# A change to a kernel

A Trainium2 kernel in Tile for eight cores. Each change is traced through the code before it is run; then its result is given, and at the end why.

## The inputs

From the reference program:

~~~python
D_MODEL = 1024
BATCH = 1
SEQ = 1024
DEPTH = 1
GRID_W = 64
N_HEADS = 8
HEAD_DIM = 64
ATTN_W = N_HEADS * HEAD_DIM
NA_WIN_H = 8
NA_WIN_W = 16
SSM_W = 512
SSM_GROUP = 16
SSM_GROUPS = SSM_W // SSM_GROUP
SSM_STATE = 64
N_DIR = 2
DT_MIN = 1e-3
DT_MAX = 1e-1
LAMBDA_RE_MAX = -1e-4
N_BRANCH = 2
IN_COLS = 3 * ATTN_W + SSM_W + N_BRANCH * D_MODEL
D_FF = 2816
PLE_DIM = 256
RMS_EPS = 1e-6
kernel_name = "hybrid_natten_s5_macaron_block"
~~~

The reference program's inputs, by name, type and shape, before any split over the cores:

~~~text
x: bfloat16 [1, 1024, 1024]
p: bfloat16 [1, 1, 1024, 256]
ffn1_norm: bfloat16 [1, 1024]
ffn1_w_gate: bfloat16 [1, 1024, 2816]
ffn1_w_up: bfloat16 [1, 1024, 2816]
ffn1_w_down: bfloat16 [1, 2816, 1024]
mix_norm: bfloat16 [1, 1024]
w_in: bfloat16 [1, 1024, 4096]
na_rpb: bfloat16 [1, 8, 15, 31]
ssm_lam_re: bfloat16 [1, 2, 32, 64]
ssm_lam_im: bfloat16 [1, 2, 32, 64]
ssm_log_dt: bfloat16 [1, 2, 32]
ssm_b_re: bfloat16 [1, 2, 32, 64, 16]
ssm_b_im: bfloat16 [1, 2, 32, 64, 16]
ssm_c_re: bfloat16 [1, 2, 32, 16, 64]
ssm_c_im: bfloat16 [1, 2, 32, 16, 64]
ssm_d: bfloat16 [1, 512]
ssm_glu_w: bfloat16 [1, 512, 512]
ssm_glu_b: bfloat16 [1, 512]
w_attn_out: bfloat16 [1, 512, 1024]
w_ssm_out: bfloat16 [1, 512, 1024]
w_out: bfloat16 [1, 1024, 1024]
ffn2_norm: bfloat16 [1, 1024]
ffn2_w_gate: bfloat16 [1, 1024, 2816]
ffn2_w_up: bfloat16 [1, 1024, 2816]
ffn2_w_down: bfloat16 [1, 2816, 1024]
ple_norm: bfloat16 [1, 1024]
ple_w_gate: bfloat16 [1, 1024, 1024]
ple_w_proj: bfloat16 [1, 256, 1024]
final_norm: bfloat16 [1024]
~~~

## The kernel

This version passes the check below. Parts that the changes do not touch are left out, as marked.

~~~python
import math
import ml_dtypes
import numpy as np
from concourse import bass, mybir
from concourse.libnrt import (
    PhysicalAddress,
    get_dma_mask_from_physical,
    logical_to_physical_core_id,
)
BF = mybir.dt.bfloat16
FH = mybir.dt.float16
F32 = mybir.dt.float32
# ... lines 13 to 18 left out
GROUPS = [list(range(8))]
NODE = 128
D = 1024
FT = 11
EPS = 1e-6
# ... lines 24 to 56 left out
def fl(t):
    return t.rearrange("p a b -> p (a b)")
class K:
    def __init__(self, tc, ins, outs):
        self.tc, self.nc, self.ins, self.out = tc, tc.nc, ins, outs[0]
    def pair_send(self, dst, src):
        tc = self.tc
        with tc.collective(replica_groups=GROUPS, shared_outs=[dst], sems=1,
                           alternate_barrier_sems=True) as cc:
            for arm in tc.SwitchCoreId([ET.Pool], n=NODE):
                ps = arm.pa.phys
                peer = PhysicalAddress.from_phys(ps ^ 1)
                cc.remote_dma(
                    dst, src, remote_sem=cc.sems[0], pid=peer.pnc, routing_id=peer.rid,
# ... lines 71 to 114 stand in the diff
        lo, hi = self.PARTS[i]
        if i == 0:
            self.ss = self.small.tile([128, 3], F32, name=f"ss_{name}")
            self.ms = self.small.tile([128, 3], F32, name=f"ms_{name}")
            self.junk = self.work.tile([128, D], BF, name="junk", tag="junk")
        ss, ms = self.ss, self.ms
        nc.scalar.activation(self.junk[:, lo:hi], h[:, lo:hi], AF.Square, accum_out=ss[:, i:i + 1],
                             scale=1.0 / 32)
        if i == 0:
            nc.gpsimd.tensor_scalar(ms[:, 0:1], ss[:, 0:1], EPS, None, ALU.add)
        else:
            nc.gpsimd.tensor_tensor(ms[:, i:i + 1], ss[:, i:i + 1], ms[:, i - 1:i], ALU.add)
    def rstd(self, ms, name):
# ... lines 128 to 150 stand in the diff
            self.nc.tensor.matmul(ps[:], lhsT=self.ident, rhs=self.cons[:], start=True, stop=True)
    CHUNKS = ((0, 2), (2, 4), (4, 6), (6, 8), (8, 11))
    def load_gu(self, f, chunks, gate=None):
        nc = self.nc
        g = self.ins[f + "_w_gate"][0].rearrange("(k p) c -> p k c", p=128)
        u = self.ins[f + "_w_up"][0].rearrange("(k p) c -> p k c", p=128)
        gu = {}
        for a, b in chunks:
            n, off = (b - a) * 128, 4096 * a
            for j, src in ((0, g), (1, u)):
                t = self.arA.tile([128, 8, n], BF, name=f"{f}_{j}_{a}", offset=off + 16 * n * j)
                if gate is not None:
                    gate(t[:, 0, 0:1])
                nc.sync.dma_start(out=t[:], in_=src[:, :, a * 128:b * 128])
# ... lines 165 to 176 left out
    def ffn(self, gu, wd, xT, recv, own=None, hooks={}, tail=None):
# ... lines 178 to 200 left out
        for f, ps in early:
# ... lines 202 to 204 left out
        for f in range(len(early), FT):
            ps = new(f)
# ... lines 207 to 210 left out
        send = self.work.tile([128, D], BF, name="send", tag="send")
# ... lines 212 to 214 left out
        for n in range(2):
            ns = slice(n * 512, n * 512 + 512)
# ... lines 217 to 223 left out
    def pieces(self, name, emit=None):
        tiles = []
        for i, (lo, hi) in enumerate(self.PARTS):
            t = (self.ps_b, self.ps_b, self.ps_a)[i].tile([128, hi - lo], F32, name=f"{name}{i}", tag="bba"[i])
            tiles.append(t)
            if emit:
                emit(t[:], lo, hi)
        return tiles
    def finish_ffn(self, ps, recv, res, name, after_recv=None):
        nc = self.nc
        xr = self.work.tile([128, D], F32, name="xr", tag="xr")
        nc.vector.scalar_tensor_tensor(xr[:], recv[:], 0.5, res, ALU.mult, ALU.add)
        if after_recv:
            after_recv(xr[:, 0:1])
        h = self.keep.tile([128, D], F32, name=name, tag="h", bufs=2)
        for i, (lo, hi) in enumerate(self.PARTS):
            nc.vector.scalar_tensor_tensor(h[:, lo:hi], ps[i][:], 0.5, xr[:, lo:hi], ALU.mult, ALU.add)
            self.rms_piece(h, i, name)
        return h, self.rstd(self.ms[:, 2:3], name)
# ... lines 243 to 255 stand in the diff
        dn = sp.tile([4, 16], BF, name="dn")
        G.dma_start(out=dn[:], in_=ins["ssm_d"][0].rearrange("(g i) -> g i", i=16))
        self.ssm_raw = (lamraw, ldt, craw, bnat, dn)
    def tmp(self, shape=(128, 8), dt=F32):
        self.n_tmp += 1
        return self.ssm.tile(list(shape), dt, name=f"sp{self.n_tmp}")
    def reduce_angle(self, a, shape, out=None):
        V, T = self.nc.vector, self.tmp
        u = T(shape) if out is None else out[0]
        V.tensor_scalar(u[:], a[:], 1.0 / TWO_PI, MAGIC, ALU.mult, ALU.add)
        V.tensor_scalar(u[:], u[:], MAGIC, None, ALU.subtract)
        r = T(shape) if out is None else out[1]
        src = a
        for c in (C1, C2, C3):
            V.scalar_tensor_tensor(r[:], u[:], -c, src[:], ALU.mult, ALU.add)
            src = r
        V.tensor_scalar(r[:], r[:], 3.1415925, -3.1415925, ALU.min, ALU.max)
        return r
    def ssm_prepare(self):
        nc, keep, sp, T = self.nc, self.keep, self.ssm, self.tmp
        V, G, idb = nc.vector, nc.gpsimd, self.ident
        self.n_tmp = 0
        lamraw, ldt, craw, bnat, dn = self.ssm_raw
# ... lines 279 to 290 left out
        G.tensor_copy(Y1b[:], Y1[:])
# ... lines 292 to 294 left out
        nc.scalar.activation(dt[:], ldt[:], AF.Exp)
# ... lines 296 to 300 left out
        nc.scalar.activation(mag[:], ld[:], AF.Exp)
        nc.scalar.activation(mag8[:], ld[:], AF.Exp, scale=8.0)
        r1 = self.reduce_angle(ang, (128, 8))
        th8 = T()
        V.tensor_scalar(th8[:], r1[:], 8.0, None, ALU.mult)
# ... lines 306 to 311 stand in the diff
        swap = sp.tile([128, 2, 64], BF, name="swapm")
        V.tensor_copy(swap[:, 0, :], idb[:, 64:128])
        V.tensor_copy(swap[:, 1, :], idb[:, 0:64])
        P = T((128, 2, 9, 8))
        V.memset(P[:, 0, 0, :], 1.0)
# ... lines 317 to 319 left out
        V.tensor_scalar(cos[:], sh2[:], -2.0, 1.0, ALU.mult, ALU.add)
        V.tensor_tensor(P[:, 0, 1, :], cos[:], mag[:], ALU.mult)
        V.tensor_tensor(P[:, 1, 1, :], sin[:], mag[:], ALU.mult)
        def cmul(dst_re, dst_im, ar, ai, br, bi, shape):
# ... lines 324 to 328 left out
            V.tensor_tensor(dst_re, t1[:], t2[:], ALU.subtract)
            V.tensor_tensor(dst_im, t3[:], t4[:], ALU.add)
        for m in (1, 2, 4):
            sl, lo = slice(m + 1, 2 * m + 1), slice(1, m + 1)
            bc = lambda q: P[:, q, m, :].unsqueeze(1).to_broadcast([128, m, 8])
            cmul(P[:, 0, sl, :], P[:, 1, sl, :], P[:, 0, lo, :], P[:, 1, lo, :], bc(0), bc(1),
                 (128, m, 8))
        A8 = keep.tile([128, 8, 128], F32, name="A8", tag="A8")
        nc.scalar.copy(A8[:], mag8[:].unsqueeze(2).to_broadcast([128, 8, 128]))
        V.memset(A8[:, :, 0:1], 0.0)
# ... lines 339 to 344 stand in the diff
        cT, dcol = sp.tile([128, 128], BF, name="cT"), sp.tile([128, 4], F32, name="dcol")
        V.tensor_copy(cT[:], tcx[:, 0, :])
        V.tensor_copy(dcol[:], tcx[:, 1, 0:4])
        l2, l2b, inv = T(), T(), T()
        V.tensor_tensor(l2[:], lre[:], lre[:], ALU.mult)
        V.tensor_tensor(l2b[:], lim, lim, ALU.mult)
        V.tensor_tensor(l2[:], l2[:], l2b[:], ALU.add)
        V.reciprocal(inv[:], l2[:])
        pm1, limn, cr, ci = T(), T(), T(), T()
        V.tensor_scalar(pm1[:], P[:, 0, 1, :], -1.0, None, ALU.add)
        V.tensor_scalar(limn[:], lim, -1.0, None, ALU.mult)
        cmul(cr[:], ci[:], pm1[:], P[:, 1, 1, :], lre[:], limn[:], (128, 8))
# ... lines 357 to 363 stand in the diff
        X2 = sp.tile([128, 8, 16], F32, name="X2")
        Y2 = sp.tile([128, 8, 16], F32, name="Y2")
        V.tensor_scalar(fl(X1[:]), cT[:], self.sgn_pm[:], None, ALU.mult)
        V.tensor_scalar(fl(X2[:]), sw[:, 0, :], -1.0, None, ALU.mult)
        V.tensor_scalar(fl(Y2[:]), sw[:, 1, :], self.sgn_mp[:], None, ALU.mult)
        b16 = lambda t: t.unsqueeze(2).to_broadcast([128, 8, 16])
# ... lines 370 to 375 left out
        BB1 = lin(Y1, cr, Y2, ci, ALU.add)
        yield
        BB2 = lin(Y2, cr, Y1, ci, ALU.subtract)
# ... lines 379 to 385 left out
        VB = sp.tile([128, 8, 8, 16], BF, name="VB")
# ... lines 387 to 417 left out
        yield
# ... lines 419 to 423 left out
        CM1 = keep.tile([128, 8, 8, 16], BF, name="CM1")
        CM2 = keep.tile([128, 8, 8, 16], BF, name="CM2")
        for CM, CL in ((CM1, CL1), (CM2, CL2)):
            G.tensor_copy(CM[:, 0:4], CL[:, 0:4, 1:9, :])
            G.tensor_copy(CM[:, 4:8], CL[:, 4:8, 1:9, :][:, :, ::-1])
        yield
        CSb = keep.tile([128, 2, 8, 128], BF, name="CSb")
        nc.scalar.activation(CSb[:, 1], pr[:], AF.Sin)
        nc.scalar.activation(rn[:], pr[:], AF.Sin, scale=0.5)
# ... lines 433 to 438 stand in the diff
            for s in range(8):
                nc.tensor.matmul(tz[:, g, s * 16:128], lhsT=Z[:, g, 112 - 16 * s:240 - 16 * s],
                                 rhs=CL1[:, g, 0:8 - s, :], start=s == 0, stop=False)
# ... lines 442 to 452 stand in the diff
            V.scalar_tensor_tensor(TZ[:, g, :], idb, dcol[:, g:g + 1], tz[:, g, :], ALU.mult, ALU.add)
        nc.scalar.copy(VM[:], tv[:])
        V.tensor_copy(VMS[:, :, 0:64], tv[:, :, 64:128])
        V.tensor_scalar(VMS[:, :, 64:128], tv[:, :, 0:64], -1.0, None, ALU.mult)
        yield
    def run(self):
        tc, nc, ins = self.tc, self.nc, self.ins
        from contextlib import ExitStack
        with ExitStack() as st:
            pool = lambda name, bufs=1, **kw: st.enter_context(tc.tile_pool(name=name, bufs=bufs, **kw))
            self.keep = keep = pool("keep")
            self.small = small = pool("small")
            self.work = work = pool("work")
            self.arW = arW = pool("arW")
            self.arA, self.arB = arA, arB = pool("arA"), pool("arB")
            PS = bass.MemoryType.PSUM
            self.ps_a = ps_a = pool("psa", 2, space=PS)
            self.ps_b = ps_b = pool("psb", 2, space=PS)
            self.ps_t = ps_t = pool("pst", 2, space=PS)
            st.enter_context(tc.manual_schedule(engines={ET.PE, ET.DVE, ET.Activation, ET.SP}))
            ssm_pool = tc.tile_pool(name="ssm", bufs=1)
            self.ssm = ssm_pool.__enter__()
# ... lines 475 to 481 stand in the diff
            nc.sync.dma_start(out=xo[:, 1, :], in_=ins["x"][0][bass.ds(128 - own_, 128), :])
            gu1 = self.load_gu("ffn1", self.CHUNKS[:1])
            g1raw = work.tile([8, 128], BF, name="g1raw")
            A.dma_start(out=g1raw[:], in_=ins["ffn1_norm"][0].rearrange("(k p) -> k p", p=128))
            self.ssm_load(A, G)
            gu1 |= self.load_gu("ffn1", self.CHUNKS[1:])
            wd1 = self.load_down("ffn1")
            win = ins["w_in"][0].rearrange("(k p) c -> p k c", p=128)
            wq = arW.tile([128, 8, 4, 64], BF, name="wq", offset=32768)
            for j, base in enumerate((0, 512, 1536, 1024)):
                nc.sync.dma_start(out=wq[:, :, j, :], in_=win[:, :, bass.ds(pid * 64 + base, 64)])
            wgt = [arW.tile([128, 8, 512], BF, name=f"wgt{n}", offset=8192 * n) for n in range(4)]
            def load_gates(ns):
                for n in ns:
                    nc.sync.dma_start(out=wgt[n][:], in_=win[:, :, 2048 + n * 512:2048 + (n + 1) * 512])
            load_gates((0, 1))
            self.ident = idb = cons[:, 0:128]
            self.identh = idh = keep.tile([128, 128], FH, name="identh")
            V.tensor_copy(idh[:], idb)
            self.mhalf = small.tile([128, 1], F32, name="mhalf")
            V.memset(self.mhalf[:], -0.5)
            self.sgn_pm = small.tile([128, 1], F32, name="sgn_pm")
            self.sgn_mp = small.tile([128, 1], F32, name="sgn_mp")
# ... lines 505 to 517 stand in the diff
            rx = []
            for s in range(2):
                A.activation(junk[:, 0:512], xo[:, s, 0:512], AF.Square, accum_out=sx[:, s:s + 1], scale=1.0 / 32)
                V.tensor_tensor_reduce(junk2[:, 0:512], xo[:, s, 512:1024], xo[:, s, 512:1024], 1.0 / D, EPS,
# ... lines 522 to 538 stand in the diff
            def other_gains():
                tgo = ps_t.tile([128, 28], BF, name="tgo", tag="tp")
                P_.transpose(tgo[:], graw[:], idb[0:28, 0:28])
                V.tensor_copy(gains[:], tgo[:])
                V.tensor_scalar(hglub[:], gains[:, 24:28], 0.5, None, ALU.mult)
            next(prep)
            next(prep)
            TE = keep.tile([128, 16, 64], BF, name="TE", tag="TE")
            BT = keep.tile([128, 9, 64], BF, name="BT")
            def bias_table():
                tr = ps_t.tile([31, 16], BF, name="trpb", tag="tp")
                P_.transpose(tr[:, 0:15], rpb[:], idb[0:15, 0:15])
                rpbT = work.tile([31, 15], BF, name="rpbT", tag="rpbT")
                V.tensor_copy(rpbT[:], tr[:, 0:15])
                return rpbT
            def bias_table2(rpbT):
                tb = ps_b.tile([128, 64, 16], F32, name="tbias", tag="b")
                for kc in range(64):
                    P_.matmul(tb[:, kc, 0:15], lhsT=cons[0:31, 192 + 63 - kc:192 + 191 - kc],
                              rhs=rpbT[:], start=True, stop=True)
                for hp, d0 in ((slice(0, 64), 0), (slice(64, 128), 1)):
                    mk = cons[hp, 128:192].unsqueeze(1).to_broadcast([64, 15, 64])
                    V.tensor_tensor(TE[hp, d0:d0 + 15, :], tb[hp, :, 0:15].rearrange("p k d -> p d k"),
                                    mk, ALU.add)
                G.memset(BT[0:64, 8, :], -1e30)
                G.memset(BT[64:128, 0, :], -1e30)
                G.tensor_copy(BT[0:64, 0:8, :], TE[0:64, 3:11, :])
# ... lines 566 to 583 stand in the diff
            uall = [arB.tile([128, 8, 4, 128], FH, name=f"uall{i}", offset=8192 * i) for i in range(2)]
            with tc.collective(replica_groups=GROUPS, shared_outs=[u[:] for u in uall], sems=2,
                               alternate_barrier_sems=True) as cc:
                ns_ = [cc.remote_dma_broadcast_einops(
                    uall[i][:].rearrange("p r k t -> p r (k t)"), fl(uT[:, 4 * i:4 * i + 4]),
                    remote_sem=cc.sems[i], repeat="R p f -> S p R f") for i in range(2)]
# ... lines 590 to 604 stand in the diff
            sP = arB.tile([64, 8, 128], BF, name="sP", offset=20480)
            U = keep.tile([128, 4, 128], BF, name="U")
            def gate_u(ap):
                G.tensor_copy(ap, uall[1][:, 0, 0, 0:1])
            def load_k(name, kt, cols, tag, gate):
                t = late.tile([128, kt, cols], BF, name=name, tag=tag)
                gate(t[:, 0, 0:1])
                nc.sync.dma_start(out=t[:], in_=ins[name][0].rearrange("(k p) c -> p k c", p=128))
                return t
            wglu = load_k("ssm_glu_w", 4, 512, "wglu", gate_u)
            wao = load_k("w_attn_out", 4, D, "wao", gate_u)
            pj = [ps_b.tile([128, 2, 512], F32, name=f"pj{j}", tag="b") for j in range(2)]
            def project(j, half):
                for n in range(2):
                    for k in range(4 * half, 4 * half + 4):
                        P_.matmul(pj[j][:, n, :], lhsT=wq[:, k, 2 * j:2 * j + 2, :],
                                  rhs=uall[half][:, 4 * n:4 * n + 4, k % 4, :],
                                  start=k == 0, stop=k == 7)
# ... lines 623 to 639 stand in the diff
            va = keep.tile([128, 8, 64], FH, name="va")
            geo, live = {}, {}
            for b in range(8):
                rs = min(max(2 * b - 4, 0), 8)
                geo[b] = (2 <= b <= 5, rs, 7 + rs - 2 * b)
            def scores(b):
                inner, rs, dr0 = geo[b]
                nk = 576 if inner else 512
                bias = fl(BT[:]) if inner else fl(TE[:])[:, dr0 * 64:dr0 * 64 + 512]
                S = ps_b.tile([128, D], F32, name="S", tag="b")
                for lo, hi in ((0, 512), (512, nk)):
                    if lo < hi:
                        P_.matmul(S[:, lo:hi], lhsT=qT[0:64, b * 128:(b + 1) * 128],
                                  rhs=kT[:, rs * 64 + lo:rs * 64 + hi], start=True, stop=False)
                        P_.matmul(S[:, lo:hi], lhsT=idb, rhs=bias[:, lo:hi], start=False, stop=True)
                mx = small.tile([128, 1], F32, name="mx", bufs=3)
# ... lines 656 to 660 left out
            def flip_p(b):
                inner = geo[b][0]
                P, sm = live[b]
                tp = ps_t.tile([128, 5, 128], FH, name="tpP", tag="tp")
# ... lines 665 to 674 left out
            def values(b):
                inner, rs, _ = geo[b]
# ... lines 677 to 681 left out
                if inner:
                    P_.matmul(O[:], lhsT=PT[0:64, 4, :], rhs=va[0:64, rs // 2 + 4, :],
                              start=False, stop=True)
                V.tensor_scalar(att[:, b, :], O[:], rc[:], None, ALU.mult)
            def transpose_v():
                tv = ps_t.tile([128, 8, 64], FH, name="tpv2", tag="tp")
                for j in range(8):
                    P_.transpose(tv[:, j, :], vT[64:128, j * 128:(j + 1) * 128], idh[64:128, 64:128])
                V.tensor_copy(va[:], tv[:])
            Ur = keep.tile([128, 4, 128], BF, name="Ur")
            vin = [arW.tile([128, 8, 128], F32, name="vin0", offset=25408),
                   work.tile([128, 8, 128], F32, name="vin1", tag="xr")]
            XX = [arW.tile([128, 8, 129], BF, name=f"XX{i}", offset=21248 + 2080 * i) for i in range(2)]
            zz = work.tile([128, 8, 128], F32, name="zz", tag="hT")
# ... lines 696 to 710 stand in the diff
            def unrotate(h):
                hs = slice(4 * h, 4 * h + 4)
                for q, eng in ((0, V), (1, G)):
                    o = XX[q][:, 0:4, 1:129] if h == 0 else XX[q][:, 4:8, 0:128][:, :, ::-1]
                    eng.tensor_tensor(o, zz[:, hs], CS[:, q, hs], ALU.mult)
            def ssm_out():
                Y = ps_a.tile([128, 4, 8, 16], F32, name="Y", tag="a")
                for g in range(4):
                    yo = fl(Y[:, g])
                    P_.matmul(yo, lhsT=U[:, g, :], rhs=TZ[:, g, :], start=True, stop=False)
                    for X, CM in ((XX[0], CM1), (XX[1], CM2)):
                        P_.matmul(yo, lhsT=X[:, g, 0:128], rhs=CM[:, g], start=False, stop=False)
# ... lines 723 to 729 stand in the diff
            G.tensor_copy(Ur[:], U[:, :, ::-1])
            def gate_s(ap):
                G.tensor_copy(ap, Ur[:, 0, 0:1])
            wso = load_k("w_ssm_out", 4, D, "wso", gate_s)
            wout = load_k("w_out", 8, D, "wout", gate_s)
            gu2 = self.load_gu("ffn2", self.CHUNKS[:2])
# ... lines 736 to 753 stand in the diff
                values(b)
            attr = arB.tile([128, 8, 64], BF, name="attr", offset=20480)
            yr = arB.tile([128, 8, 64], BF, name="yr", offset=21504)
            with tc.collective(replica_groups=GROUPS, shared_outs=[yr[:], attr[:]], sems=2,
                               alternate_barrier_sems=True) as cc:
                ny = cc.remote_dma_broadcast_einops(yr[:], gy[:], remote_sem=cc.sems[0],
                                                    rearrange="R (S c) t e -> S (c t) R e")
                na = cc.remote_dma_broadcast_einops(attr[:], att[:], remote_sem=cc.sems[1],
                                                    rearrange="R P S F -> S P R F")
                cc.wait_inc(cc.sems[0], ny, acquire=[yr[:]])
                cc.wait_inc(cc.sems[1], na, acquire=[attr[:]])
            four = work.tile([128, 4, 4, 128], BF, name="four", tag="hT")
            aT, yT, hy, y2 = (four[:, i] for i in range(4))
            gates(1)
            tY = ps_t.tile([128, 4, 128], BF, name="tY", tag="tp")
            for k in range(4):
                P_.transpose(tY[:, k, :], fl(yr[:])[:, k * 128:(k + 1) * 128], idb)
            V.tensor_copy(yT, tY[:])
            A.mul(hy, tY[:], 0.5)
            tA = ps_t.tile([128, 4, 128], BF, name="tA", tag="tp")
            for k in range(4):
                P_.transpose(tA[:, k, :], fl(attr[:])[:, k * 128:(k + 1) * 128], idb)
            V.tensor_copy(aT, tA[:])
            def gate_dma(ap):
                G.tensor_copy(ap, aT[:, 0, 0:1])
            gu2 |= self.load_gu("ffn2", self.CHUNKS[2:], gate_dma)
            zt = work.tile([128, 4, 128], F32, name="zt", tag="junk")
            glp = ps_a.tile([128, 4, 128], F32, name="gl", tag="a")
            for c in range(4):
                for k in range(4):
                    P_.matmul(glp[:, c, :], lhsT=wglu[:, k, c * 128:(c + 1) * 128], rhs=yT[:, k, :],
# ... lines 785 to 790 stand in the diff
            for src_, w, pp in ((aT, wao, (pa[:, 0:4], pa[:, 4:8])), (y2, wso, pb)):
                for c in range(8):
                    for k in range(4):
                        P_.matmul(pp[c // 4][:, c % 4, :], lhsT=w[:, k, c * 128:(c + 1) * 128], rhs=src_[:, k, :],
                                  start=k == 0, stop=k == 3)
            ma = work.tile([128, 8, 128], BF, name="ma", tag="hs")
            mb = work.tile([128, 8, 128], BF, name="mb", tag="send")
            mT = work.tile([128, 8, 128], BF, name="mT", tag="uT")
            hv = [slice(0, 4), slice(4, 8)]
            for h in hv:
                V.scalar_tensor_tensor(ma[:, h], tg[:, h], 1.0, pa[:, h], ALU.add, ALU.mult)
            for i, h in enumerate(hv):
                V.scalar_tensor_tensor(mb[:, h], tg[:, 8 + 4 * i:12 + 4 * i], 1.0, pb[i][:],
                                       ALU.add, ALU.mult)
                V.tensor_tensor(mT[:, h], ma[:, h], mb[:, h], ALU.add)
            po = self.pieces("po")
            h2 = keep.tile([128, D], F32, name="h2", tag="h", bufs=2)
            for ks in (range(0, 4), range(4, 8)):
                for (lo, hi), o in zip(self.PARTS, po):
                    for k in ks:
                        P_.matmul(o[:], lhsT=mT[:, k, :], rhs=wout[:, k, lo:hi], start=k == 0, stop=k == 7)
            self.warm(6)
            for i, (lo, hi) in enumerate(self.PARTS):
                V.scalar_tensor_tensor(h2[:, lo:hi], po[i][:], 0.5, h1[:, lo:hi], ALU.mult, ALU.add)
                self.rms_piece(h2, i, "f2")
# ... lines 816 to 822 stand in the diff
            wpg = arW.tile([128, 8, D], BF, name="wpg", offset=0)
            wgv = ins["ple_w_gate"][0].rearrange("(k p) c -> p k c", p=128)
            for n in range(2):
                nc.sync.dma_start(out=wpg[:, :, n * 512:(n + 1) * 512], in_=wgv[:, :, n * 512:(n + 1) * 512])
            wpp = late.tile([128, 4, D], BF, name="wpp", tag="wao")
            nc.sync.dma_start(out=wpp[:, 0:2, :], in_=ins["ple_w_proj"][0].rearrange("(k p) c -> p k c", p=128))
            fng = keep.tile([128, D], BF, name="fng", tag="TE")
            nc.sync.dma_start(out=fng[:], in_=ins["final_norm"][:].partition_broadcast(128))
            recv2 = keep.tile([128, D], BF, name="recv2", tag="recv")
            pT = work.tile([128, 2, 128], BF, name="pT")
            ppS = keep.tile([128, D], F32, name="ppS", tag="A8")
            def token_p():
                tpp = ps_t.tile([128, 2, 128], BF, name="tpp", tag="tp")
                for k in range(2):
                    P_.transpose(tpp[:, k, :], pt[:, k * 128:(k + 1) * 128], idb)
                A.copy(pT[:], tpp[:])
            def project_p():
                for n in range(2):
                    ns = slice(n * 512, n * 512 + 512)
                    pp = ps_t.tile([128, 512], F32, name="pproj", tag="tp")
                    for k in range(2):
                        P_.matmul(pp[:], lhsT=pT[:, k, :], rhs=wpp[:, k, ns], start=k == 0, stop=k == 1)
                    A.mul(ppS[:, ns], pp[:], 0.5)
            ps = self.ffn(gu2, wd2, x2T, recv2, own=x2o, hooks={8: token_p}, tail=project_p)
# ... lines 847 to 856 stand in the diff
            quarters = [slice(256 * i, 256 * i + 256) for i in range(4)]
            pg = [(ps_a, ps_b)[i % 2].tile([128, 256], F32, name=f"pgate{i}", tag="ab"[i % 2]) for i in range(4)]
            for i, ns in enumerate(quarters):
                for k in range(8):
                    P_.matmul(pg[i][:], lhsT=uP[:, k, :], rhs=wpg[:, k, ns], start=k == 0, stop=k == 7)
# ... lines 862 to 878 stand in the diff
~~~

## The check

Each version is built for the chip and then run in the instruction-level simulator with its race detector on. The run must end, and the outputs must be finite and agree with the reference within bounds. A version can fail by a data race, a semaphore race, a deadlock, NaN or inf, wrong values, a read of memory that it has not written, or a refusal by the build. The simulator fills memory that was never written with NaN and refuses most reads of bytes that still belong to an earlier tile. Tile gives a tile its slot at its first write; tiles of one tag take their slots in the order in which the code first writes them, while other ready work may be reordered; a deadlock over slots is found when the kernel is built.

## Change 1, to the kernel above

~~~diff
--- before.py
+++ after.py
@@ -71,44 +71,46 @@
                     dma_engine_mask=get_dma_mask_from_physical(ps, ps ^ 1),
                 )
             cc.wait_inc(cc.sems[0], 16, acquire=[dst])
-    def gather_out(self, hg, ms, pid):
+    def gather_out(self, hg, ss, ms, pid):
         tc, nc = self.tc, self.nc
-        got = self.arA.tile([128, 8, D], BF, name="got", offset=0)
-        gms = self.small.tile([128, 8], F32, name="gms")
-        hv = [slice(0, 512), slice(512, 1024)]
+        got = self.arA.tile([128, 8, D + 2], BF, name="got", offset=0)
+        cols = (slice(0, 512), slice(512, 768), slice(768, D + 2))
         parts = ((0, 2), (2, 4), (4, 6), (6, 8))
-        with tc.collective(replica_groups=GROUPS, shared_outs=[got[:], gms[:]], sems=6,
+        with tc.collective(replica_groups=GROUPS, shared_outs=[got[:]], sems=6,
                            alternate_barrier_sems=True) as cc:
             for arm in tc.SwitchCoreId([ET.Pool], n=NODE):
                 r = arm.logical % 8
                 phys = [logical_to_physical_core_id(arm.logical - r + i) for i in range(8)]
                 mask = [get_dma_mask_from_physical(p, phys[0]) for p in phys]
                 root = PhysicalAddress.from_phys(phys[0])
-                def put(dst, src, sem):
-                    cc.remote_dma(dst, src, remote_sem=cc.sems[sem], pid=root.pnc, routing_id=root.rid,
-                                  dma_engine_mask=mask[r])
-                put(got[:, r, hv[0]], hg[:, hv[0]], 0)
-                put(got[:, r, hv[1]], hg[:, hv[1]], 2 + r // 2)
-                put(gms[:, r:r + 1], ms, 1)
+                def put(i, sem):
+                    cc.remote_dma(got[:, r, cols[i]], hg[:, cols[i]], remote_sem=cc.sems[sem], pid=root.pnc,
+                                  routing_id=root.rid, dma_engine_mask=mask[r])
+                put(0, 0)
+                put(1, 1)
+                nc.gpsimd.tensor_tensor(ms[:, 3:4], ss[:, 3:4], ms[:, 2:3], ALU.add)
+                nc.gpsimd.tensor_tensor(ms[:, 3:4], ms[:, 3:4], self.mhalf[:], ALU.pow)
+                nc.gpsimd.tensor_copy(hg[:, D:D + 1], ms[:, 3:4])
+                nc.gpsimd.tensor_tensor(hg[:, D + 1:D + 2], ms[:, 3:4], hg[:, D:D + 1], ALU.subtract)
+                put(2, 2 + r // 2)
                 if r == 0:
                     bits = [m.bit_count() for m in mask]
-                    cc.wait_inc(cc.sems[0], sum(bits), acquire=[got[:, :, hv[0]]])
-                    cc.wait_inc(cc.sems[1], sum(bits), acquire=[gms[:]])
+                    for i in range(2):
+                        cc.wait_inc(cc.sems[i], sum(bits), acquire=[got[:, :, cols[i]]])
                     for i, (a, b) in enumerate(parts):
-                        cc.wait_inc(cc.sems[2 + i], sum(bits[a:b]), acquire=[got[:, a:b, hv[1]]])
+                        cc.wait_inc(cc.sems[2 + i], sum(bits[a:b]), acquire=[got[:, a:b, cols[2]]])
         o = self.out[0].rearrange("(r p) f -> p r f", r=8)
         with tc.If(pid == 0):
-            rs = self.small.tile([128, 8], F32, name="rs")
-            nc.gpsimd.tensor_tensor(rs[:], gms[:], self.mhalf[:].to_broadcast([128, 8]), ALU.pow)
-            fin = [self.arA.tile([128, b - a, D], BF, name=f"fin{a}", offset=16384 + 2048 * a)
-                   for a, b in parts]
-            for i, (a, b) in enumerate(parts):
-                for q in range(a, b):
-                    if q in (1, 5, 7):
-                        nc.scalar.mul(fin[i][:, q - a, :], got[:, q, :], rs[:, q:q + 1])
-                    else:
-                        nc.vector.tensor_scalar(fin[i][:, q - a, :], got[:, q, :], rs[:, q:q + 1], None, ALU.mult)
-                nc.sync.dma_start(out=o[:, a:b], in_=fin[i][:])
+            rs_ = self.small.tile([128, 8], F32, name="rs")
+            nc.vector.tensor_tensor(rs_[:], got[:, :, D], got[:, :, D + 1], ALU.add)
+            for q in range(8):
+                fin = self.arA.tile([128, D], BF, name=f"fin{q}", offset=16896 + 2048 * q)
+                rs = rs_[:, q:q + 1]
+                if q in (1, 4, 6):
+                    nc.scalar.mul(fin[:], got[:, q, 0:D], rs)
+                else:
+                    nc.vector.tensor_scalar(fin[:], got[:, q, 0:D], rs, None, ALU.mult)
+                nc.sync.dma_start(out=o[:, q], in_=fin[:])
     PARTS = ((0, 512), (512, 768), (768, 1024))
     def rms_piece(self, h, i, name):
         nc = self.nc
@@ -128,23 +130,31 @@
         r = self.small.tile([128, 1], F32, name=f"rstd_{name}")
         self.nc.gpsimd.tensor_tensor(r[:], ms, self.mhalf[:], ALU.pow)
         return r
-    def norm_T(self, h, gain, dst3, name, r, split=True):
+    def scaled(self, h, r, tag="hs", split=True):
         nc = self.nc
-        hs = self.work.tile([128, D], FH, name="hs", tag="hs")
+        hs = self.work.tile([128, D], FH, name="hs", tag=tag)
         nc.vector.tensor_scalar(hs[:, 0:512], h[:, 0:512], r[:], None, ALU.mult)
         if split:
             nc.scalar.mul(hs[:, 512:1024], h[:, 512:1024], r[:])
         else:
             nc.vector.tensor_scalar(hs[:, 512:1024], h[:, 512:1024], r[:], None, ALU.mult)
-        cut = 5
+        return hs
+    def flip(self, hs):
         tp = [self.ps_t.tile([128, 8, 128], FH, name=f"tp{i}", tag="tp") for i in range(2)]
         for k in range(8):
-            nc.tensor.transpose(tp[k >= cut][:, k, :], hs[:, k * 128:(k + 1) * 128], self.identh[:])
-        for a, b in ((0, 2), (2, cut)):
+            self.nc.tensor.transpose(tp[k >= 5][:, k, :], hs[:, k * 128:(k + 1) * 128], self.identh[:])
+        return tp
+    def gained(self, tp, gain, dst3):
+        nc = self.nc
+        for a, b in ((0, 2), (2, 5)):
             nc.vector.tensor_tensor(dst3[:, a:b, :], tp[0][:, a:b, :],
                                     gain[:, a:b].unsqueeze(2).to_broadcast([128, b - a, 128]), ALU.mult)
-        for k in range(cut, 8):
+        for k in range(5, 8):
             nc.scalar.activation(dst3[:, k, :], tp[1][:, k, :], AF.Copy, scale=gain[:, k:k + 1])
+    def norm_T(self, h, gain, dst3, r):
+        self.gained(self.flip(self.scaled(h, r)), gain, dst3)
+    def table(self, func):
+        self.nc.scalar.activation(self.idle[:], self.mhalf[:], func)
     def warm(self, n):
         ps = self.ps_a.tile([128, 512], F32, name="warm", tag="a")
         for _ in range(n):
@@ -243,13 +253,13 @@
     def ssm_load(self, A, G):
         ins, sp = self.ins, self.ssm
         lamraw = sp.tile([8, 2, 64], BF, name="lamraw")
-        bnat = self.work.tile([8, 2, 1024], BF, name="bnat", tag="xr")
-        for j, n in ((0, "ssm_b_re"), (1, "ssm_b_im")):
-            G.dma_start(out=bnat[:, j, :], in_=ins[n][0].rearrange("d g p i -> (d g) (p i)"))
         for j, n in ((0, "ssm_lam_re"), (1, "ssm_lam_im")):
             A.dma_start(out=lamraw[:, j, :], in_=ins[n][0].rearrange("d g p -> (d g) p"))
         ldt = sp.tile([128, 8], BF, name="ldt")
         A.dma_start(out=ldt[:], in_=ins["ssm_log_dt"][0].rearrange("d g -> (d g)").partition_broadcast(128))
+        bnat = self.work.tile([8, 2, 1024], BF, name="bnat", tag="xr")
+        for j, n in ((0, "ssm_b_re"), (1, "ssm_b_im")):
+            A.dma_start(out=bnat[:, j, :], in_=ins[n][0].rearrange("d g p i -> (d g) (p i)"))
         craw = sp.tile([128, 2, 64], BF, name="craw")
         for j, n in ((0, "ssm_c_re"), (1, "ssm_c_im")):
             G.dma_start(out=craw[:, j, :], in_=ins[n][0].rearrange("d g o p -> (d g o) p"))
@@ -306,6 +316,7 @@
         r8 = self.reduce_angle(th8, (128, 8))
         yield
         sin, sh = T(), T()
+        self.table(AF.Silu)
         nc.scalar.activation(sin[:], r1[:], AF.Sin)
         nc.scalar.activation(sh[:], r1[:], AF.Sin, scale=0.5)
         yield
@@ -339,6 +350,7 @@
         yield
         d8 = sp.tile([4, 8, 16], BF, name="d8")
         V.tensor_copy(d8[:], dn[:].unsqueeze(1).to_broadcast([4, 8, 16]))
+        yield
         tcx = self.ps_t.tile([128, 8, 128], BF, name="tpc", tag="tp")
         nc.tensor.transpose(tcx[:, 0, :], fl(craw[:]), idb)
         nc.tensor.transpose(tcx[:, 1, 0:4], fl(d8[:]), idb[0:4, 0:4])
@@ -357,7 +369,7 @@
         V.tensor_tensor(cr[:], cr[:], inv[:], ALU.mult)
         V.tensor_tensor(ci[:], ci[:], inv[:], ALU.mult)
         yield
-        sw = self.ps_b.tile([128, 2, 128], F32, name="sw", tag="b")
+        sw = self.ps_t.tile([128, 2, 128], F32, name="sw", tag="tp")
         nc.tensor.matmul(sw[:, 0, :], lhsT=fl(swap[:]), rhs=cT[:], start=True, stop=True)
         nc.tensor.matmul(sw[:, 1, :], lhsT=fl(swap[:]), rhs=fl(Y1b[:]), start=True, stop=True)
         X1 = sp.tile([128, 8, 16], F32, name="X1")
@@ -433,6 +445,11 @@
         V.tensor_tensor(rn[:], rn[:], rn[:], ALU.mult)
         V.tensor_scalar(CSb[:, 0], rn[:], -2.0, 1.0, ALU.mult, ALU.add)
         yield
+        VM = keep.tile([128, 8, 128], BF, name="VM")
+        VMS = keep.tile([128, 8, 128], BF, name="VMS")
+        tv = self.ps_a.tile([128, 8, 128], BF, name="tpv", tag="a")
+        for k in range(8):
+            nc.tensor.transpose(tv[:, k, :], fl(VB[:, k]), idb)
         TZ = keep.tile([128, 4, 128], BF, name="TZ")
         tz = self.ps_a.tile([128, 4, 128], F32, name="tz", tag="a")
         for g in range(4):
@@ -442,11 +459,6 @@
             for s in range(8):
                 nc.tensor.matmul(tz[:, g, 0:(s + 1) * 16], lhsT=Z[:, 4 + g, 112 - 16 * s:240 - 16 * s],
                                  rhs=CLr[:, g, 7 - s:8, :], start=False, stop=s == 7)
-        VM = keep.tile([128, 8, 128], BF, name="VM")
-        VMS = keep.tile([128, 8, 128], BF, name="VMS")
-        tv = self.ps_t.tile([128, 8, 128], BF, name="tpv", tag="tp")
-        for k in range(8):
-            nc.tensor.transpose(tv[:, k, :], fl(VB[:, k]), idb)
         self.ssm_m = (CM1, CM2, TZ, VM, VMS, CSb, A8)
         yield
         for g in range(4):
@@ -475,7 +487,7 @@
             P_, V, A, G = nc.tensor, nc.vector, nc.scalar, nc.gpsimd
             self.cons = cons = keep.tile([128, 512], BF, name="cons")
             A.dma_start(out=cons[:], in_=nc.inline_tensor(_constants(), name="c_all")[:])
-            pid = nc.partition_id()
+            pid = nc.sync.partition_id()
             own_ = (pid % 2) * 128
             xo = keep.tile([128, 2, D], BF, name="xo", tag="xo")
             nc.sync.dma_start(out=xo[:, 0, :], in_=ins["x"][0][bass.ds(own_, 128), :])
@@ -505,13 +517,13 @@
             for t, s in ((self.sgn_pm, 1.0), (self.sgn_mp, -1.0)):
                 V.memset(t[0:64], s)
                 V.memset(t[64:128], -s)
+            self.idle = small.tile([128, 1], F32, name="idle")
             prep = self.ssm_prepare()
-            self.warm(8)
+            self.warm(5)
             next(prep)
-            tgn = ps_b.tile([128, 8], BF, name="tgain", tag="b")
+            tgn = ps_t.tile([128, 8], BF, name="tgain", tag="tp")
             P_.transpose(tgn[:], g1raw[:], idb[0:8, 0:8])
             g1 = keep.tile([128, 8], F32, name="g1")
-            V.tensor_copy(g1[:], tgn[:])
             junk = work.tile([128, D], BF, name="junkx", tag="junk")
             junk2 = work.tile([128, D], BF, name="junky", tag="send")
             sx, mx_ = small.tile([128, 2], F32, name="sx"), small.tile([128, 2], F32, name="mx_")
@@ -522,17 +534,20 @@
                                        ALU.mult, ALU.add, accum_out=mx_[:, s:s + 1])
                 G.tensor_tensor(sx[:, s:s + 1], sx[:, s:s + 1], mx_[:, s:s + 1], ALU.add)
                 rx.append(self.rstd(sx[:, s:s + 1], f"x{s}"))
+            V.tensor_copy(g1[:], tgn[:])
             xT = work.tile([128, 2, 8, 128], FH, name="xT", tag="xT")
+            hsx = [self.scaled(xo[:, s, :], rx[s], tag=("hs", "uT")[s], split=s == 1) for s in range(2)]
             for s in range(2):
-                self.norm_T(xo[:, s, :], g1, xT[:, s], f"x{s}", rx[s], split=s == 1)
+                self.gained(self.flip(hsx[s]), g1, xT[:, s])
             graw = work.tile([28, 128], BF, name="graw")
-            for i, n in enumerate(("mix_norm", "ffn2_norm", "ple_norm", "ssm_glu_b")):
-                nk = 4 if i == 3 else 8
-                G.dma_start(out=graw[8 * i:8 * i + nk, :], in_=ins[n][0].rearrange("(k p) -> k p", p=128))
             rpb = work.tile([15, 31], BF, name="rpb")
-            G.dma_start(out=rpb[:], in_=ins["na_rpb"][0][0])
             pt = work.tile([128, 256], BF, name="pt")
-            G.dma_start(out=pt[:], in_=ins["p"][0][0])
+            def late_loads():
+                for i, n in enumerate(("mix_norm", "ffn2_norm", "ple_norm", "ssm_glu_b")):
+                    nk = 4 if i == 3 else 8
+                    G.dma_start(out=graw[8 * i:8 * i + nk, :], in_=ins[n][0].rearrange("(k p) -> k p", p=128))
+                G.dma_start(out=rpb[:], in_=ins["na_rpb"][0][0])
+                G.dma_start(out=pt[:], in_=ins["p"][0][0])
             gains = keep.tile([128, 28], F32, name="gains")
             gm, g2, gp = (gains[:, 8 * i:8 * i + 8] for i in range(3))
             hglub = keep.tile([128, 4], F32, name="hglub")
@@ -566,18 +581,19 @@
                 G.tensor_copy(BT[64:128, 1:9, :], TE[64:128, 4:12, :])
             step = lambda: next(prep)
             box = []
-            hooks = {f: step for f in range(0, 9)}
-            hooks[10] = lambda: (step(), other_gains(), box.append(bias_table()))
+            hooks = {f: step for f in range(1, 10)}
+            hooks[0] = lambda: (late_loads(), step())
+            hooks[10] = lambda: (step(), self.table(AF.Exp), other_gains(), box.append(bias_table()))
             recv1 = keep.tile([128, D], BF, name="recv1", tag="recv")
             ps = self.ffn(gu1, wd1, xT, recv1, own=xT[:, 0], hooks=hooks, tail=lambda: bias_table2(box[0]))
             step()
-            dst = wgt[2]
+            pid = nc.partition_id()
             def after_recv(t):
                 A.copy(wgt[2][:, 0, 0:1], t)
                 load_gates((2, 3))
             h1, r1 = self.finish_ffn(ps, recv1, xo[:, 0, :], "h1", after_recv)
             uT = work.tile([128, 8, 128], FH, name="uT", tag="uT")
-            self.norm_T(h1[:], gm, uT, "m", r1)
+            self.norm_T(h1[:], gm, uT, r1)
             step()
             ssm_pool.__exit__(None, None, None)
             late = st.enter_context(tc.tile_pool(name="late", bufs=1, reuse_waits="tile"))
@@ -590,15 +606,15 @@
                 for i in range(2):
                     cc.wait_inc(cc.sems[i], ns_[i], acquire=[uall[i][:]])
             tg = work.tile([128, 16, 128], BF, name="tg", tag="xT")
-            def gates(n, lo=0, hi=4):
-                ps = ps_a.tile([128, 4, 128], F32, name="gps", tag="a")
+            def gates(n, lo=0, hi=4, pool=ps_a, tag="a"):
+                ps = pool.tile([128, 4, 128], F32, name="gps", tag=tag)
                 for c in range(lo, hi):
                     for k in range(8):
                         P_.matmul(ps[:, c, :], lhsT=wgt[n][:, k, c * 128:(c + 1) * 128], rhs=uT[:, k, :],
                                   start=k == 0, stop=k == 7)
                 A.activation(tg[:, 4 * n + lo:4 * n + hi, :], ps[:, lo:hi], AF.Tanh, scale=0.5)
-            gates(2)
-            gates(3)
+            gates(2, pool=ps_b, tag="b")
+            gates(3, pool=ps_b, tag="b")
             qT = arB.tile([128, 1024], FH, name="qv", offset=16384)
             vT = qT
             kT = arB.tile([64, 1024], FH, name="kT", offset=18432)
@@ -623,17 +639,18 @@
             project(1, 0)
             project(0, 0)
             project(1, 1)
-            V.tensor_copy(sP[:].rearrange("p t (n c) -> p n t c", n=2),
-                          pj[1][0:64].rearrange("p n (c t) -> p n t c", t=8))
+            for n in range(2):
+                V.tensor_copy(sP[:, :, n * 64:(n + 1) * 64], pj[1][0:64, n].rearrange("p (c t) -> p t c", t=8))
+                A.copy(vT[64:128, n * 512:(n + 1) * 512], pj[1][64:128, n])
             sd = nc.dram_tensor("s_scratch", [64, 1024], BF)
             nc.sync.dma_start(out=sd[:], in_=fl(sP[:]))
             sdv = sd[:].rearrange("(g i) (t c) -> t i g c", i=16, t=8)
             for t in range(8):
-                (nc.sync, A)[t % 2].dma_start(out=U[t * 16:(t + 1) * 16], in_=sdv[t])
-            A.copy(vT[64:128, :].rearrange("p (n t) -> p n t", n=2), pj[1][64:128])
+                (nc.sync, G)[t % 2].dma_start(out=U[t * 16:(t + 1) * 16], in_=sdv[t])
             project(0, 1)
-            A.mul(qT[0:64, :].rearrange("p (n t) -> p n t", n=2), pj[0][0:64], 0.125)
-            V.tensor_copy(kT[:].rearrange("p (n t) -> p n t", n=2), pj[0][64:128])
+            for n in range(2):
+                A.mul(qT[0:64, n * 512:(n + 1) * 512], pj[0][0:64, n], 0.125)
+                V.tensor_copy(kT[:, n * 512:(n + 1) * 512], pj[0][64:128, n])
             CM1, CM2, TZ, VM, VMS, CS, A8 = self.ssm_m
             att = late.tile([128, 8, 64], BF, name="att")
             gy = late.tile([128, 8, 64], BF, name="gy")
@@ -696,15 +713,15 @@
             for q in range(2):
                 G.memset(XX[q][:, 0:4, 0:1], 0.0)
                 G.memset(XX[q][:, 4:8, 128:129], 0.0)
-            def state_inputs(h):
+            def state_input(h, i):
                 hs = slice(4 * h, 4 * h + 4)
-                for i in range(2):
-                    Vp = ps_a.tile([128, 4, 128], F32, name=f"V{i}{h}", tag="a")
-                    for g in range(4):
-                        P_.matmul(Vp[:, g, :], lhsT=(VM, VMS)[i][:, 4 * h + g, :],
-                                  rhs=(U, Ur)[h][:, g, :], start=True, stop=True)
-                    V.tensor_tensor(vin[i][:, hs], Vp[:], CS[:, i, hs], ALU.mult)
-                G.tensor_tensor(vin[0][:, hs], vin[0][:, hs], vin[1][:, hs], ALU.add)
+                Vp = ps_a.tile([128, 4, 128], F32, name=f"V{i}{h}", tag="a")
+                for g in range(4):
+                    P_.matmul(Vp[:, g, :], lhsT=(VM, VMS)[i][:, 4 * h + g, :],
+                              rhs=(U, Ur)[h][:, g, :], start=True, stop=True)
+                V.tensor_tensor(vin[i][:, hs], Vp[:], CS[:, i, hs], ALU.mult)
+                if i:
+                    G.tensor_tensor(vin[0][:, hs], vin[0][:, hs], vin[1][:, hs], ALU.add)
             def scan(h):
                 hs = slice(4 * h, 4 * h + 4)
                 V.tensor_tensor_scan(fl(zz[:, hs]), fl(A8[:, hs]), fl(vin[0][:, hs]), 0.0, ALU.mult, ALU.add)
@@ -723,7 +740,7 @@
                         P_.matmul(yo, lhsT=X[:, 4 + g, 1:129], rhs=CM[:, 4 + g], start=False,
                                   stop=X is XX[1])
                 return Y
-            gates(0)
+            gates(0, 0, 2)
             scores(0)
             transpose_v()
             scores(1)
@@ -736,18 +753,24 @@
             def finish_y():
                 Y = ssm_out()
                 A.activation(gy[:].rearrange("p t (g o) -> p g t o", g=4), Y[:], AF.Gelu_apprx_tanh)
+            before = {
+                2: lambda: state_input(0, 1),
+                3: lambda: state_input(1, 1),
+            }
             extra = {
                 0: lambda: None,
-                1: lambda: state_inputs(0),
-                2: lambda: (state_inputs(1), scan(0)),
-                3: lambda: (scan(1), unrotate(0)),
-                4: lambda: unrotate(1),
-                5: lambda: self.warm(1),
+                1: lambda: state_input(0, 0),
+                2: lambda: state_input(1, 0),
+                3: lambda: scan(0),
+                4: lambda: (scan(1), unrotate(0), self.warm(1)),
+                5: lambda: (unrotate(1), self.warm(1)),
                 6: finish_y,
                 7: lambda: None,
             }
+            gates(0, 2, 4)
             for b in range(8):
                 flip_p(b)
+                before.get(b, lambda: None)()
                 if b < 6:
                     scores(b + 2)
                 extra[b]()
@@ -785,6 +808,7 @@
                               start=k == 0, stop=k == 3)
             for c in range(4):
                 A.activation(zt[:, c, :], glp[:, c, :], AF.Tanh, bias=hglub[:, c:c + 1], scale=0.5)
+            self.table(AF.Silu)
             V.scalar_tensor_tensor(fl(y2), fl(zt[:]), 1.0, fl(hy), ALU.add, ALU.mult)
             pa = ps_b.tile([128, 8, 128], F32, name="pa", tag="b")
             pb = [ps_a.tile([128, 4, 128], F32, name=f"pb{i}", tag="a") for i in range(2)]
@@ -816,7 +840,7 @@
             r2 = self.rstd(self.ms[:, 2:3], "f2")
             x2T = work.tile([128, 2, 8, 128], FH, name="x2T", tag="xT")
             x2o = work.tile([128, 8, 128], FH, name="x2o", tag="uT")
-            self.norm_T(h2[:], g2, x2o, "f2", r2)
+            self.norm_T(h2[:], g2, x2o, r2)
             self.pair_send(fl(x2T[:, 1]), fl(x2o[:]))
             G.tensor_copy(x2T[:, 0], x2o[:])
             wd2 = self.load_down("ffn2", lambda ap: G.tensor_copy(ap, x2T[:, 1, 0, 0:1]))
@@ -847,10 +871,10 @@
             self.warm(8)
             h3, r3 = self.finish_ffn(ps, recv2, h2[:], "h3")
             uP = work.tile([128, 8, 128], FH, name="uP", tag="uT")
-            self.norm_T(h3[:], gp, uP, "ple", r3)
+            self.norm_T(h3[:], gp, uP, r3)
             sg = keep.tile([128, D], F32, name="sg", tag="xo")
             h4 = keep.tile([128, D], F32, name="h4", tag="h", bufs=2)
-            hg = work.tile([128, D], BF, name="hg", tag="send")
+            hg = work.tile([128, D + 2], BF, name="hg", tag="hg")
             junk = work.tile([128, D], BF, name="junk4", tag="junk")
             ss = small.tile([128, 4], F32, name="ss4")
             ms = small.tile([128, 4], F32, name="ms4")
@@ -862,17 +886,23 @@
             def square(i):
                 ns = quarters[i]
                 A.activation(junk[:, ns], h4[:, ns], AF.Square, accum_out=ss[:, i:i + 1], scale=1.0 / 32)
+            def gain(eng, i):
+                eng.tensor_tensor(hg[:, quarters[i]], h4[:, quarters[i]], fng[:, quarters[i]], ALU.mult)
             for i, ns in enumerate(quarters):
                 A.activation(sg[:, ns], pg[i][:], AF.Tanh, scale=0.5)
                 if i:
                     square(i - 1)
                 V.scalar_tensor_tensor(sg[:, ns], sg[:, ns], 1.0, ppS[:, ns], ALU.add, ALU.mult)
+                if i == 3:
+                    gain(V, 2)
                 V.tensor_tensor(h4[:, ns], sg[:, ns], h3[:, ns], ALU.add)
-                V.tensor_tensor(hg[:, ns], h4[:, ns], fng[:, ns], ALU.mult)
+                if i < 2:
+                    gain(G, i)
             square(3)
-            V.tensor_scalar(ms[:, 0:1], ss[:, 0:1], EPS, None, ALU.add)
-            for i in range(1, 4):
-                V.tensor_tensor(ms[:, i:i + 1], ss[:, i:i + 1], ms[:, i - 1:i], ALU.add)
-            self.gather_out(hg, ms[:, 3:4], pid)
+            gain(V, 3)
+            G.tensor_scalar(ms[:, 0:1], ss[:, 0:1], EPS, None, ALU.add)
+            for i in range(1, 3):
+                G.tensor_tensor(ms[:, i:i + 1], ss[:, i:i + 1], ms[:, i - 1:i], ALU.add)
+            self.gather_out(hg, ss, ms, pid)
 def kernel(tc, ins, outs):
     K(tc, ins, outs).run()
~~~

### Trace

1. The diff, hunk by hunk.
 - gather_out: `got` becomes [128, 8, 1026] BF at arA offset 0; `gms` goes; semaphores are 0, 1 and 2–5; Pool arithmetic sits in each arm; eight `fin` tiles start at 16896.
 - norm_T is split into scaled, flip and gained; `table` is added.
 - ssm_load: `bnat` loads move from G to A.
 - ssm_prepare: `table(AF.Silu)`, one more `yield`, `sw` moves from tag b to tp, `tpv` from tp to a and ahead of `tz`.
 - run: `pid` is first sync-only, later rebuilt; `tgn` goes to tp; both `hs` tiles are made before the flips (tags hs, uT); loads move to hook 0; hooks shift.
 - gates(2) and gates(3) use tag b; the projection copies are split by n; U loads use sync and G.
 - state_input is per (h, i); gates(0) is split in two.
 - The tail: `hg` is [128, 1026] under a new tag; gains are split between G and V; the `ms` sums move to G.

2. gather_out indices. `cols` is 0:512, 512:768, 768:1026, which covers 1026 columns once. Each core r puts part 0 on semaphore 0, part 1 on 1, part 2 on 2 + r // 2. For r = 0 that is 2, for r = 3 it is 3, for r = 7 it is 5. The root waits for `sum(bits)` on 0 and 1, and `sum(bits[a:b])` on 2 + i with parts (0,2)…(6,8). Each wait needs every increment its semaphore receives, so no early increment of another transfer can satisfy it.

3. Who writes `hg` before the puts? The loop gives quarter 0 and 1 by `gain(G, i)` and quarter 2 by `gain(V, 2)` at i == 3; behind it quarter 3 comes by `gain(V, 3)`. Quarter 2 of h4 is written one trip earlier on V. Columns 1024 and 1025 are written in the arm just before put(2). Put 0 reads 0:512 and put 1 reads 512:768, so the late writes do not touch bytes in flight. All four quarters and both extra columns have a writer.

4. The arithmetic in the arm. ms0 = ss0 + EPS, ms1 and ms2 add ss1 and ss2 on G; the arm makes ms3 = ss3 + ms2, then ms3^-0.5. Squares use scale 1/32, so their sum is a mean over 1024. Column D holds the bf16 rounding and D+1 the remainder; the root adds them into F32, recovering about 16 bits. All operands are SBUF, legal for GpSimd. The Trainium skill's GPSIMD page warns that Pool instructions are not ordered between cores; here the operands are tiles, and Tile adds the waits between their conflicting accesses.

5. Can exclusive arms wait on one another, since each arm writes `hg[:, D:D + 1]` after another arm's put reads it? One arm runs per core, and arms already hold puts that write `got` and conditional waits. The accesses are declared on tiles, with RAW inside an arm going from Pool writes to the put. No printed line makes one arm depend on another at run time; the builder's treatment of arms is not visible.

6. Space in arA. `got` takes 8 × 1026 × 2 = 16416 bytes, below 16896. The last `fin` ends at 16896 + 8 × 2048 = 33280. The last gate/up chunk starts at 32768 and holds 2 × 8 × 384 × 2 = 12288 bytes, ending at 45056, so the arena does not grow. `got` now laps 32 bytes into chunk a=4; `shared_outs=[got[:]]` covers the whole tile. `hg` adds about 2 KiB to work; the total cannot be formed.

7. The `pid` split. Sync-only `pid` feeds `own_` and the `wq` loads, all on `nc.sync`. `tc.If(pid == 0)` comes after `pid = nc.partition_id()`, so the vector and scalar branches have a value. `dst` was assigned and is not read in the printed code.

8. Generator count. Before, the calls were 1 + 2 + 9 + 1 + 2 = 15; now hooks 0–9 give 10, so 16. One `yield` was added. The last call still runs the TZ, VM and VMS evacuation; the one before it, right after the first ffn, writes `tv` and `tz`. Hook 10's step is then the CSb one, followed by the Exp table.

9. Slots of tag a there: could PE hang? Pieces 2 of the ffn holds one a slot; `tv` takes the other, `tz` waits for piece 2. That is released by V in finish_ffn, which reads recv1 and pieces, all produced earlier on PE. V has nothing from `tz` ahead of that read. Then `tz` proceeds, norm_T uses only tp, and the last step releases both. No cycle. `tv` is 8 × 128 × 2 = 2048 bytes, one bank.

10. Tag tp early on. `tgn` takes a slot; `V.tensor_copy(g1[:], tgn[:])` precedes V's scaled work, so it frees before the two flip tiles are needed. Flip 0's tiles are read by gained on V and A before flip 1 is gained. `hsx[1]` on A comes ahead of A's gained, so A never waits behind itself. `sw` at 1 KiB fits, and its V readers follow in the same step. `xT` readers come afterwards.

11. Is `graw`, `rpb` or `pt` read before its load? Loads are issued in hook 0, `other_gains` and `bias_table` run in hook 10, `pt` in token_p of ffn2. The writes come first in program order, so the dependencies are tracked. `idle` is created before `prep` is first advanced; `mhalf` is set by V.memset. Silu and Exp of −0.5 are finite.

12. Projection copies. `sP[:, :, n*64:(n+1)*64]` is [64, 8, 64], and 512 columns viewed (c t) give t = 8, c = 64. vT, qT and kT get 0:512 and 512:1024. V reads partitions 0–63 and A 64–127 of a bank: the PSUM page says different quadrants of one bank run clean, and Tile serializes the pairs anyway.

13. Attention loop. Order at b=1: state_input(0,0); b=2: (0,1), then (1,0); b=3: (1,1), then scan(0); b=4: scan(1), unrotate(0); b=5: unrotate(1); b=6: finish_y. Each scan follows both its inputs and the G add. gates(0, 0, 2) and gates(0, 2, 4) write and read only their own columns; together they fill tg 0:4. gates(2) and gates(3) in tag b release through Tanh on A before the pj tiles reuse the slots.

14. Weighing. No place yields a missing writer, an uncounted increment or a slot cycle. The riskiest new access is the put of `hg[:, 768:1026]` just behind Pool writes in a core-specific arm; it closes on the tracked write of columns D and D+1 and the full `sum(bits[a:b])` wait. Remaining doubt is arm handling and the work pool's space. The forecast is a pass.

Verdict before the run: it passes the check (chance of passing: 77 in 100).

### Result

The version passed the check.

## Why change 1 passed

A near version produced NaN or inf:

~~~text
concourse.bass_interp.WorkerFailure: Worker process crashed during simulation: 2 (exit code 1), 4 (exit code 1)
Worker 2 raised bass_rust.NonfiniteError: hg_2517 has 1 nan elements, 0.0030281007751937986%
(The other workers' errors are in this exception's `raised`, and on stderr.)
~~~

From that version to this one:

~~~diff
--- before.py
+++ after.py
@@ -90,5 +90,7 @@
                 put(1, 1)
                 nc.gpsimd.tensor_tensor(ms[:, 3:4], ss[:, 3:4], ms[:, 2:3], ALU.add)
-                nc.gpsimd.tensor_tensor(hg[:, D:D + 2].bitcast(F32), ms[:, 3:4], self.mhalf[:], ALU.pow)
+                nc.gpsimd.tensor_tensor(ms[:, 3:4], ms[:, 3:4], self.mhalf[:], ALU.pow)
+                nc.gpsimd.tensor_copy(hg[:, D:D + 1], ms[:, 3:4])
+                nc.gpsimd.tensor_tensor(hg[:, D + 1:D + 2], ms[:, 3:4], hg[:, D:D + 1], ALU.subtract)
                 put(2, 2 + r // 2)
                 if r == 0:
@@ -100,7 +102,9 @@
         o = self.out[0].rearrange("(r p) f -> p r f", r=8)
         with tc.If(pid == 0):
+            rs_ = self.small.tile([128, 8], F32, name="rs")
+            nc.vector.tensor_tensor(rs_[:], got[:, :, D], got[:, :, D + 1], ALU.add)
             for q in range(8):
                 fin = self.arA.tile([128, D], BF, name=f"fin{q}", offset=16896 + 2048 * q)
-                rs = got[:, q, D:D + 2].bitcast(F32)
+                rs = rs_[:, q:q + 1]
                 if q in (1, 4, 6):
                     nc.scalar.mul(fin[:], got[:, q, 0:D], rs)
~~~

The place where it could most easily have broken is the reciprocal root carried in the two extra columns of `hg`. The near version wrote it as raw F32 bits through `hg[:, D:D + 2].bitcast(F32)`, into a BF tile. The low half of an F32 word is arbitrary mantissa bits, so read as bf16 it can be a NaN pattern although the F32 value is finite. The message fits: `hg_2517 has 1 nan elements, 0.0030281007751937986%`, where that share is one in 33024, that is 128 × 258, the elements of `hg[:, 768:1026]`, the source of `put(2, 2 + r // 2)`. The likely checker is therefore a finiteness test on that send's source at the tile's own dtype; the message does not name the instruction.

This version stores numbers that are bf16 in their own right: `nc.gpsimd.tensor_copy(hg[:, D:D + 1], ms[:, 3:4])` puts the rounded value, the next line puts the remainder by `ALU.subtract`, and the root adds `got[:, :, D]` and `got[:, :, D + 1]` into the F32 tile `rs_`. Both halves are finite for a finite `ms`. That the data of this send were tested as bf16 is read off the message's element count; the message does not state it.

On a chip. No chip run of this version is shown, and a pass in the simulator leaves that open.

The trace in hindsight. The forecast was right. Step 4 decided it: "column D holds the bf16 rounding and D+1 the remainder", though it did not say that raw F32 bits there would have read as NaN.
Step 6 holds: the last `fin` ends at 33280, and 2 × 8 × 384 × 2 = 12288 is both tiles together, 16 × 384 = 6144 bytes each, with the second at 32768 + 6144 = 38912, so the pair ends at 45056. Step 9 is false in "all produced earlier on PE" for recv1, which is an SBUF tile, while TensorE writes only PSUM; the absence of a cycle does not turn on it. Step 12's "V reads partitions 0–63 and A 64–127" holds for `pj[1]` only; for `pj[0]` A reads 0–63 and V 64–127, which leaves its conclusion as it is. Steps 5 and 9 rested partly on builder behaviour and left-out ffn lines; the pass settles those doubts in the simulator, with the work-pool space.

To carry over. When a wider value is carried inside a narrower float tile, check what each narrow element reads as: raw F32 halves can be bf16 NaN patterns, a rounded value plus remainder cannot if the value is finite and rounds to a finite one.
